# A change to a kernel

A Trainium2 kernel in raw Bass. Each change is traced through the code before it is run; then its result is given, and at the end why.

## The inputs

From the reference program:

~~~python
D_MODEL = 1024
BATCH = 1
SEQ = 256
DEPTH = 2
DEC_BATCH = 8
DEC_SEQ = 4
PAST_LEN = 2048
PAGE_SIZE = 128
N_MIXERS = 2
N_CONV_LAYERS = (DEPTH + N_MIXERS - 1) // N_MIXERS
N_RET_LAYERS = DEPTH // N_MIXERS
CONV_DIM = D_MODEL
CONV_WIDTH = 3
RET_HEADS = 4
RET_DK = D_MODEL // RET_HEADS
RET_DV = 2 * RET_DK
RET_CHUNK = 128
ROPE_BASE = 10000.0
N_MEM = 256
XA_HEADS = 4
XA_DIM = D_MODEL // XA_HEADS
XA_WIDTH = XA_HEADS * XA_DIM
N_GROUPS = 4
EXPERTS_PER_GROUP = 8
N_EXPERTS = N_GROUPS * EXPERTS_PER_GROUP
TOP_K_IN_GROUP = 2
EXPERT_FF = 256
EPS = 1e-6
CONV_MIX_W = 3 * CONV_DIM
CONV_IN = CONV_MIX_W + XA_WIDTH
CONV_OUT_IN = CONV_DIM + XA_WIDTH
RET_MIX_W = 2 * RET_HEADS * RET_DK + 2 * RET_HEADS * RET_DV
RET_IN = RET_MIX_W + XA_WIDTH
RET_OUT_IN = RET_HEADS * RET_DV + XA_WIDTH
kernel_name = 'hybrid_conv_retention_hmoe_step'
_drawn_inputs = setup_inputs
def setup_inputs(seed: int = 0) -> dict:
    key = jax.random.key(seed)
    ks = jax.random.split(key, 24)
    f32 = jnp.float32
    def nrm(k, shape, scale):
        return jax.random.normal(k, shape, f32) * scale
    return {
        'x_prompt': nrm(ks[0], (BATCH, SEQ, D_MODEL), 1.0),
        'x_sample': nrm(ks[1], (DEC_BATCH, DEC_SEQ, D_MODEL), 1.0),
        'state_conv': nrm(ks[2], (N_CONV_LAYERS, DEC_BATCH, CONV_WIDTH - 1, CONV_DIM), 1.0),
        'state_ret': nrm(ks[3], (N_RET_LAYERS, DEC_BATCH, RET_HEADS, RET_DK, RET_DV), 0.25),
        'cache_mem_k': nrm(ks[4], (DEPTH, DEC_BATCH, N_MEM, XA_HEADS, XA_DIM), 1.0),
        'cache_mem_v': nrm(ks[5], (DEPTH, DEC_BATCH, N_MEM, XA_HEADS, XA_DIM), 1.0),
        'mem_prompt': nrm(ks[6], (BATCH, N_MEM, D_MODEL), 1.0),
        'norm_mix': 1.0 + nrm(ks[7], (DEPTH, D_MODEL), 0.02),
        'norm_ffn': 1.0 + nrm(ks[8], (DEPTH, D_MODEL), 0.02),
        'mem_norm': 1.0 + nrm(ks[9], (DEPTH, D_MODEL), 0.02),
        'w_mem_kv': nrm(ks[10], (DEPTH, D_MODEL, 2 * XA_WIDTH), D_MODEL ** -0.5),
        'conv_w_in': nrm(ks[11], (N_CONV_LAYERS, D_MODEL, CONV_IN), D_MODEL ** -0.5),
        'conv_w': nrm(ks[12], (N_CONV_LAYERS, CONV_WIDTH, CONV_DIM), CONV_WIDTH ** -0.5),
        'conv_w_out': nrm(ks[13], (N_CONV_LAYERS, CONV_OUT_IN, D_MODEL), CONV_OUT_IN ** -0.5),
        'ret_w_in': nrm(ks[14], (N_RET_LAYERS, D_MODEL, RET_IN), D_MODEL ** -0.5),
        'ret_gn': 1.0 + nrm(ks[15], (N_RET_LAYERS, RET_HEADS * RET_DV), 0.02),
        'ret_w_out': nrm(ks[16], (N_RET_LAYERS, RET_OUT_IN, D_MODEL), RET_OUT_IN ** -0.5),
        'moe_w_group': nrm(ks[17], (DEPTH, D_MODEL, N_GROUPS), D_MODEL ** -0.5),
        'moe_w_router': nrm(ks[18], (DEPTH, D_MODEL, N_EXPERTS), D_MODEL ** -0.5),
        'moe_w_gate_up': nrm(ks[19], (DEPTH, N_EXPERTS, D_MODEL, 2 * EXPERT_FF), D_MODEL ** -0.5),
        'moe_w_down': nrm(ks[20], (DEPTH, N_EXPERTS, EXPERT_FF, D_MODEL), EXPERT_FF ** -0.5),
        'final_norm': 1.0 + nrm(ks[21], (D_MODEL,), 0.02),
    }
def setup_inputs(seed=0):
    import zlib
    import numpy as np
    out = dict(_drawn_inputs(seed))
    spreads = {}
    factors = {'mem_norm': 2.768, 'ret_gn': 3.099, 'final_norm': 2.752}
    for name, (base, spread) in spreads.items():
        noise = np.random.default_rng([zlib.crc32(name.encode()), seed]).standard_normal(out[name].shape)
        drawn = base * np.exp(spread * noise) if base else spread * noise
        out[name] = __import__('jax').numpy.asarray(drawn.astype(out[name].dtype))
    for name, factor in factors.items():
        out[name] = (out[name] * factor).astype(out[name].dtype)
    return out
~~~

## The kernel

This version passes the check below. Parts that the changes do not touch are left out, as marked.

~~~python
from contextlib import ExitStack
import numpy as np
import concourse.bass as bass
from concourse import mybir
F32 = mybir.dt.float32
I32 = mybir.dt.int32
U32 = mybir.dt.uint32
ALU = mybir.AluOpType
ACT = mybir.ActivationFunctionType
AX = mybir.AxisListType
P = 128
D = 1024
KD = D // P
TP, NB, NS = 256, 8, 4
TD = NB * NS
T = TP + TD
PAST = 2048
NM = 256
H = 4
DV = 512
FF = 256
NE, NG = 32, 4
EPG = NE // NG
EPS = 1e-6
SLOT = 4096
R = 7
SPILL = 6
CAP = 32
PASSES = -(-T // CAP)
# ... lines 30 to 32 left out
SPILL_DVE = {"began": 1, "selected": 2, "gated": 3, "x_out": 5, "xt_out": 7, "gates_out": 8, "silu": 9, "act": 10,
             "actT_out": 11, "rows_out": 13, "added": 21}
STEP_PE, STEP_DVE = 14, 20
BIG = 3.0e38
# ... lines 37 to 50 stand in the diff
         + [("rin", 12), ("rin", 13)]
# ... lines 52 to 55 left out
AT = {name: n for n, name in enumerate(RING)}
SPILL_AT = {("dn", (l, PACKS - 1, 1)): l for l in range(2)}
# ... lines 58 to 64 stand in the diff
        at += w
    return out, at
def parameter_columns():
    cols = [("mix0", 8), ("mix1", 8), ("ffn0", 8), ("ffn1", 8), ("mem0", 8), ("mem1", 8), ("final", 8),
# ... lines 69 to 76 left out
def build(nc, a):
    with ExitStack() as ctx:
# ... lines 79 to 81 left out
        def S(name):
            if name not in sems:
                sems[name] = ctx.enter_context(nc.semaphore(name))
            return sems[name]
# ... lines 86 to 88 left out
        xT_ = sb("xT", KD * T)
        hT_ = sb("hT", KD * T)
        small = sb("small", 96)
        arena = sb("arena", 20992)
        bank = [ctx.enter_context(nc.psum_tensor(f"bank{i}", [P, 512], F32)) for i in range(8)]
        def C(name, rows=P):
            o, w = CC[name]
            return cst[0:rows, o:o + w]
        def G(name):
            o, w = PC[name]
            return par[:, o:o + w]
        def ar(off, n):
            return arena[:, off:off + n]
        def v3(ap, k):
            return ap.rearrange("p (k t) -> p k t", k=k)
        HM1, KTO, VO, SQO, CATO, PHO, QMO = 0, 2048, 4096, 6144, 8448, 15360, 18688
        xT, hT = v3(xT_[:, :], KD), v3(hT_[:, :], KD)
        hm1 = v3(ar(HM1, KD * NM), KD)
        KT = v3(ar(KTO, 2048), 8)
        V = v3(ar(VO, 2048), 2)
        sq = v3(ar(SQO, KD * T), KD)
# ... lines 110 to 136 left out
        bn6, mv, gv = small[:, 36:48], small[:, 48:52], small[:, 52:56]
        idle = small[0:1, 62:63]
        nrm = ar(PHO + 2752, 576)
        ms, rstd = nrm[:, 0:288], nrm[:, 288:576]
        ro = [PHO]
        def rt(n, dt=F32):
# ... lines 143 to 149 stand in the diff
        gf, ng, ne, gs, es, fr = (rt(3) for _ in range(6))
        pen = v3(rt(12), 3)
        lem = rt(96).rearrange("p (b g e) -> p b g e", b=3, g=NG)
        ef, pe2, idxf = (v3(rt(6), 3) for _ in range(3))
        oh = rt(192).rearrange("p (b k e) -> p b k e", b=3, k=2)
        prod = rt(192).rearrange("p (b k e) -> p b k e", b=3, k=2)
# ... lines 156 to 174 stand in the diff
        def landed(eng, name):
            n = AT[name]
            eng.wait_ge(S(f"landed{n % R}"), 16 * (n // R + 1))
# ... lines 178 to 184 stand in the diff
            return ar(o[kind], half), ar(o[kind] + half, half)
# ... lines 186 to 191 left out
                [bank[b][:, 0:T] for b in (4, 5, 4, 5)]
# ... lines 193 to 200 stand in the diff
                l, i, part = c
                eng.wait_ge(S("gu_sum" if k == "gu" else "y_sum"), (4 if k == "gu" else 2) * (PACKS * l + i) + part + 1)
                return
            sem, v = {"kv0": ("kv_sum", 2 * (c + 1)), "kv1": ("kv_sum", 8 + 2 * (c + 1)),
# ... lines 205 to 211 left out
        def _(sp):
# ... lines 213 to 225 left out
            def spill(L):
                sp.wait_ge(S(f"npass{L}"), 1)
                more = sp.value_load(npass[0:1, L:L + 1], min_val=0, max_val=PASSES - 1)
                with sp.If(more > 0):
                    sp.wait_ge(S("y_added"), KD * PACKS * (L + 1))
                    with sp.Fori(0, more) as p:
                        with sp.Fori(0, PACKS) as i:
                            sp.wait_ge(S(f"spill_dve{L}"), p * (STEP_DVE * PACKS) + i * STEP_DVE + SPILL_DVE["began"])
                            for j in range(SPILL):
                                src = a["gu"][bass.ds(i * 4 + (L * 4 * PACKS + j), 1)] if j < 4 else \
                                    a["dn"][bass.ds(i * 2 + (L * 2 * PACKS + j - 4), 1)]
                                sp.dma_start(slot(j), src.rearrange("a p n -> p (a n)")) \
                                  .then_inc(S(f"spill_landed{L}"), 16)
                    sp.wait_ge(S(f"spilled{L}"), 1)
# ... lines 240 to 256 stand in the diff
            for name in SEQ:
# ... lines 258 to 261 left out
                if n >= R:
                    wait_used(sp, RING[n - R])
# ... lines 264 to 270 left out
        def _(pe):
            def norm_sum(name, n):
                if name in COLLECTED:
                    pe.wait_ge(S("squares_added"), COLLECTED[name] + 1)
                for k in (0, KD - 1) if name in COLLECTED else range(KD):
# ... lines 276 to 282 stand in the diff
                w = v3(landed(pe, (f"kv{i}", c)), KD)
                if c < 2:
                    for o in range(2):
                        f = (2 * mb + o) * P
                        for k in range(KD):
                            if i == 0 and j == 0 and o == 0:
                                pe.wait_ge(S("normed"), k + 1)
                            mm = pe.matmul(bank[KV_BANKS[i][j]][:, o * NM:(o + 1) * NM], w[:, k, f:f + P],
                                           src[:, k, :], start=(k == 0), stop=(k == KD - 1), skip_group_check=True)
                    mm.then_inc(S("kv_sum"), 1)
                    return
                for k in range(KD):
                    mm = pe.matmul(bank[KV_BANKS[i][j]][:, :], src[:, k, mb * P:(mb + 1) * P], w[:, k, :],
                                   start=(k == 0), stop=(k == KD - 1))
                mm.then_inc(S("kv_sum"), 1)
            def attention(i):
                pe.wait_ge(S("qmask_x"), i + 1)
                for c in range(4):
                    k2 = landed(pe, (f"kc{i}", c)).rearrange("p (b h m) -> p b h m", b=2, h=8)
                    for bi in range(2):
                        for dt in range(2):
                            for h in range(H):
                                b = 2 * c + bi
                                mm = pe.matmul(bank[0][32 * h:32 * h + 32, 0:NM],
                                               qm[:, 2 * h + dt, 32 * b:32 * b + 32], k2[:, bi, 2 * h + dt, :],
                                               start=(b == 0 and dt == 0), stop=(b == NB - 1 and dt == 1),
                                               skip_group_check=True)
# ... lines 310 to 348 left out
                for c in range(4):
# ... lines 350 to 352 left out
                    for bi in range(2):
                        for mb in range(2):
                            for h in range(H):
                                b = 2 * c + bi
                                mm = pe.matmul(bank[7][32 * h:32 * h + 32, 0:NM],
# ... lines 358 to 360 left out
                                               skip_group_check=True)
# ... lines 362 to 366 left out
            def project_out(i, kt):
                name, per = (("cout", 2), ("rout", 1))[i]
                for o in range(KD):
# ... lines 370 to 372 left out
                    if o >= 4:
                        pe.wait_ge(S("res_add"), 8 * i + o - 3)
# ... lines 375 to 418 stand in the diff
                        mm = pe.matmul(dst[n][:, :], sel[0:m, b, :], htok[b][0:m, n * 512:(n + 1) * 512],
# ... lines 420 to 460 left out
            def experts(L):
# ... lines 462 to 469 left out
                def combine(i):
# ... lines 471 to 473 left out
                    for o in range(KD):
                        if o == 1:
                            pe.wait_ge(S("actT_out"), PACKS * L + min(i + 2, PACKS))
# ... lines 477 to 483 stand in the diff
                        pe.wait_ge(S(f"npass{L}"), 1)
                        more = pe.value_load(npass[0:1, L:L + 1], min_val=0, max_val=PASSES - 1)
# ... lines 486 to 489 left out
                    for c in range(4):
# ... lines 491 to 502 stand in the diff
                    turn_gates().then_inc(S("gt_turned"), 1)
# ... lines 504 to 571 left out
            for c in range(8):
                project_in("cin", c, hT, conv_drained)
            pe.wait_ge(S("conv_out"), 8)
# ... lines 575 to 586 stand in the diff
                pe.wait_ge(S("kvar_ready"), 2 * h + half + 1)
# ... lines 588 to 606 left out
            def fold_outputs(h):
                pe.wait_ge(S("d_ocr"), h + 1)
                pe.wait_ge(S("r_std"), h + 1)
                pe.matmul(bank[4][32 * h:32 * h + 32, :], C("fold")[:, 0:TD], ocr, start=True, stop=True,
                          skip_group_check=True).then_inc(S("d_fold"), 1)
# ... lines 612 to 686 left out
            def cross_states(h):
                for f in range(2):
                    st = landed(pe, ("st", 2 * h + f)).rearrange("p (j d n) -> p j d n", j=4, d=2)
                    for dt in range(2):
                        for j in range(4):
                            b = 4 * f + j
                            pe.matmul(bank[7][32 * j:32 * j + 32, :], qm[:, 2 * h + dt, 32 * b:32 * b + 32],
                                      st[:, j, dt, :], start=(f == 0 and dt == 0), stop=(j > 0 and f == 1 and dt == 1),
                                      skip_group_check=True)
                pe.wait_ge(S("r_std"), h + 1)
                g = slice(32 * h, 32 * h + 32)
                pe.matmul(bank[7][0:TD, :], STd[g, :], vdec[g, :], start=False, stop=True,
                          skip_group_check=True).then_inc(S("d_cross"), 1)
# ... lines 700 to 729 left out
            project_in("rin", 13, hT, last_drained)
            pe.wait_ge(S("qx_out1"), 5)
            pe.wait_ge(S("d_state"), 64)
# ... lines 733 to 780 stand in the diff
                act.wait_ge(S("d_state"), 16 * h + 8 * (f + 1))
# ... lines 782 to 785 left out
            def attention(i):
                act.wait_ge(S("normed"), NORM_DONE[f"mix{i}"])
                act.activation(idle, C("eps")[0:1, :], ACT.Exp)
                for j in range(9):
# ... lines 790 to 793 left out
                    act.activation(Pm[j % 2], src[:, 0:NM], ACT.Exp, bias=nb_[:, j:j + 1], scale=1.0 / 16,
                                   accum_out=rs[:, j:j + 1]).then_inc(S("exp_done"), 1)
# ... lines 796 to 799 left out
                act.activation(od, bank[7][:, 0:NM], ACT.Copy).then_inc(S("od_out"), 1)
            def turned(i, j):
# ... lines 802 to 804 left out
                    act.wait_ge(S("pv_sum"), 4 * i + h - 1)
# ... lines 806 to 825 stand in the diff
                    act.activation(xg[:, 0:512], bank[0][:, :], ACT.Copy).then_inc(S("xg_out_a"), 1)
                def turned_out(i):
                    act.wait_ge(S("xg_turned"), 2 * PACKS * L + 2 * i + 1)
                    act.activation(xgT[:, 0:4, :], v3(bank[0][:, :], 4), ACT.Copy).then_inc(S("xt_out_a"), 1)
                picked_out(0)
                turned_out(0)
                for i in range(PACKS):
                    if i == PACKS - 1:
                        act.wait_ge(S(f"npass{L}"), 1)
                        more = act.value_load(npass[0:1, L:L + 1], min_val=0, max_val=PASSES - 1)
                    act.wait_ge(S("gu_sum"), 4 * PACKS * L + 4 * i + 4)
# ... lines 837 to 844 stand in the diff
                    act.activation(GT, bank[7][:, 0:T], ACT.Copy).then_inc(S("gt_out"), 1)
# ... lines 846 to 848 left out
                    act.activation(yo[:, 0:512], bank[5][:, :], ACT.Copy).then_inc(S("y_out_a"), 1)
# ... lines 850 to 862 left out
            for c in range(8):
# ... lines 864 to 866 left out
                act.activation(c_sb[c % 2], bank[4 * (c % 2)][:, 0:T], ACT.Copy).then_inc(S("c_out"), 1)
# ... lines 868 to 876 stand in the diff
                c = 3 * h + 1
                for q in range(2):
                    act.wait_ge(S("rin_sum"), 4 * c + q + 1)
                    act.activation(vtok[:, q, :], bank[4 + q][:, :], ACT.Copy).then_inc(S("r_vtok"), 1)
                act.wait_ge(S("rin_sum"), 4 * c + 4)
                act.activation(ocr, bank[6][:, :], ACT.Copy).then_inc(S("r_vpart"), 1)
# ... lines 883 to 915 left out
            for o in range(4):
                act.wait_ge(S("rin_sum"), 4 * 13 + o + 1)
                act.activation(qx[:, 4 + o, :], rin_banks(13)[o], ACT.Copy).then_inc(S("qx_out1"), 1)
                if o == 2:
# ... lines 920 to 926 stand in the diff
        @block.vector
        def _(dve):
            def V_(ins):
                chain(dve, "vector_chain", ins)
            def add_square(name, n, k):
                if k < 1 or k == KD - 1:
                    return
                dve.wait_ge(S("squared"), KD * NORM[name] + k + 1)
                ins = dve.tensor_tensor(sq[:, 0, 0:n], sq[:, 0, 0:n], sq[:, k, 0:n], ALU.add)
                if k < KD - 2:
                    V_(ins)
# ... lines 938 to 944 stand in the diff
                        dve.scalar_tensor_tensor(out=dst[:, k, :], in0=src[:, k, :], scalar=G(gname)[:, k:k + 1],
                                                 in1=rstd[:, 0:n], op0=ALU.mult, op1=ALU.mult) \
                           .then_inc(S("normed"), 1)
            def memory_kv():
                for j in range(4, 8):
                    dve.wait_ge(S("kv_sum"), j + 1)
                    dve.tensor_copy(V[:, j % 2, (j // 2 - 2) * 512:(j // 2 - 1) * 512], bank[j][:, :]) \
                       .then_inc(S("v_out"), 1)
            def attention(i, xo):
# ... lines 954 to 998 left out
# ... lines 999 to 1039 stand in the diff
                V_(dve.tensor_tensor(pe2, e8[:, :, 0:2], es.unsqueeze(2).to_broadcast([P, 3, 2]), ALU.mult))
                V_(dve.tensor_tensor(fr, pe2[:, :, 0], pe2[:, :, 1], ALU.add))
                V_(dve.tensor_tensor(fr, fr, gs, ALU.mult))
                V_(dve.reciprocal(fr, fr))
                V_(dve.tensor_scalar(fr, fr, 0.5, None, ALU.mult))
                V_(dve.tensor_tensor(pe2, pe2, fr.unsqueeze(2).to_broadcast([P, 3, 2]), ALU.mult))
                for k in range(2):
# ... lines 1047 to 1056 stand in the diff
                dve.tensor_copy(npass[0:1, i:i + 1], npf[0:1, :]).then_inc(S(f"npass{i}"), 1)
            def chosen_slots(e):
                return dve.tensor_tensor(onehot, C("slots").unsqueeze(1).unsqueeze(1).to_broadcast([P, 3, PK, CAP]),
# ... lines 1060 to 1070 left out
            def experts(L):
# ... lines 1072 to 1076 left out
                def picked_out(i):
                    dve.wait_ge(S("x_picked"), PACKS * L + i + 1)
                    dve.tensor_copy(xg[:, 512:1024], bank[1][:, :]).then_inc(S("xg_out_d"), 1)
                def turned_out(i):
                    dve.wait_ge(S("xg_turned"), 2 * PACKS * L + 2 * i + 2)
                    dve.tensor_copy(xgT[:, 4:8, :], v3(bank[1][:, :], 4)).then_inc(S("xt_out_d"), 1)
                def add_pack(i):
                    for o in range(KD):
# ... lines 1085 to 1090 stand in the diff
                dve.wait_ge(S("gated"), PACKS * L + 1)
# ... lines 1092 to 1183 left out
            for c in range(8):
# ... lines 1185 to 1208 left out
                dve.tensor_tensor(cat[:, c, :], y, bk[2], ALU.mult).then_inc(S("conv_out"), 1)
            dve.wait_ge(S("conv_out"), 8)
# ... lines 1211 to 1217 stand in the diff
            V_(dve.memset(qm_, 0.0))
            cos, sin = C("cos"), C("sin")
# ... lines 1220 to 1242 left out
            for h in range(H):
# ... lines 1244 to 1269 left out
                for q in range(2):
                    dve.wait_ge(S("r_oturn"), 2 * h + q + 1)
                    dst = cat[:, 4 * h:4 * h + 4, q * P:(q + 1) * P]
# ... lines 1273 to 1280 left out
            for e in range(4):
                dst = cat[:, 0:16, TP:T].rearrange("p (h e) t -> p h e t", e=4)[:, :, e, :]
# ... lines 1283 to 1288 left out
            states_out(H - 1, 3)
# ... lines 1290 to 1296 stand in the diff
        @block.gpsimd
        def _(pool):
            def store_memory():
                pool.wait_ge(S("kt_out"), 4)
                pool.dma_start(a["out_mk"][0], KT).then_inc(S("keys_stored0"), 16)
                pool.wait_ge(S("v_out"), 4)
                pool.dma_start(a["out_mv"][0].rearrange("(m p) n -> p m n", p=P), V).then_inc(S("values_stored0"), 16)
# ... lines 1304 to 1309 stand in the diff
                pool.wait_ge(S("y_added"), KD * PACKS * L + KD * PACKS)
# ... lines 1311 to 1316 left out
            pool.dma_start(a["out_cvp"], cvp).then_inc(S("conv_stored"), 16)
            pool.dma_start(a["out_cvs"], cvs).then_inc(S("conv_stored"), 16)
            pool.wait_ge(S("conv_stored"), 32)
            route(0)
# ... lines 1321 to 1327 stand in the diff
            pool.tensor_tensor(gv[:, 0:1], mv[:, 1:2], C("neghalf")[:, 0:1], ALU.pow).then_inc(S("r_pow"), 1)
            route(1)
            experts(1)
            for q in range(2):
                ks = slice(4 * q, 4 * q + 4)
                pool.wait_ge(S("normed"), NORM_DONE["final"] - 4 + 4 * q)
# ... lines 1334 to 1379 left out
    row, tok = i // TD, i % TD
# ... lines 1381 to 1386 left out
    tok = np.arange(3)[None, :] * P + i[:, None]
# ... lines 1388 to 1403 left out
    o["cout"] = tiles(x["conv_w_out"][0], 16, 2)
# ... lines 1405 to 1434 left out
    mv = r["out_mv"].reshape(2, 1, NM, H, 256)
# ... lines 1436 to 1450 left out
~~~

## The check

Each version is built for the chip and then run in the instruction-level simulator with its race detector on. The run must end, and the outputs must be finite and agree with the reference within bounds. A version can fail by a data race, a semaphore race, a deadlock, NaN or inf, wrong values, a read of memory that it has not written, or a refusal by the build. The simulator fills memory that was never written with NaN and refuses most reads of bytes that still belong to an earlier tile.

## Change 1, to the kernel above

~~~diff
--- before.py
+++ after.py
@@ -37,14 +37,14 @@
 BLK = [(0, 128), (128, 128), (256, 32)]
 LOGG = [float(np.log1p(-np.exp2(-5.0 - h))) for h in range(H)]
 SEQ_A = ([("kv0", c) for c in range(4)] + [("cin", c) for c in range(8)] + [("kc0", c) for c in range(4)]
-         + [("vc0", c) for c in range(4)] + [("cout", c) for c in range(4)] + [("kv1", c) for c in (0, 1)])
-VALUES_IN = {2: 2, 4: 3}
+         + [("vc0", c) for c in range(4)] + [("cout", c) for c in range(4)] + [("kv1", 0)])
+MEMORY_IN = {1: 1, 3: 2, 5: 3}
 def pack_sequence(l):
     out = []
     for i in range(PACKS):
         out += [("gu", (l, i, c)) for c in range(4)]
-        if l == 0 and i in VALUES_IN:
-            out.append(("kv1", VALUES_IN[i]))
+        if l == 0 and i in MEMORY_IN:
+            out.append(("kv1", MEMORY_IN[i]))
         out += [("dn", (l, i, n)) for n in range(2)]
     return out
 SEQ_B = ([x for h in range(H) for x in [("rin", 3 * h + c) for c in range(3)] + [("st", 2 * h + f) for f in range(2)]]
@@ -58,7 +58,7 @@
 def constant_columns():
     cols = [("ident", P), ("ones", P), ("tri", P), ("iota", NE), ("cos", T), ("sin", T),
             ("decay", H * 2 * P), ("dmask", TD), ("inner", H * NS), ("tail", 2 * H), ("kvm", 2 * H), ("fold", P),
-            ("neghalf", 2), ("eps", 1), ("valid", 3), ("thr", PASSES - 1), ("slots", CAP)]
+            ("neghalf", 3), ("eps", 1), ("valid", 3), ("thr", PASSES - 1), ("slots", CAP)]
     at, out = 0, {}
     for n, w in cols:
         out[n] = (at, w)
@@ -143,7 +143,8 @@
             x = ar(ro[0], n)
             ro[0] += n
             return x if dt == F32 else x.bitcast(dt)
-        rl = v3(rt(108), 3)
+        rlx = v3(rt(120), 3)
+        rl = rlx[:, :, 0:NG + NE]
         lgp, gm8, em8, e8 = (v3(rt(24), 3) for _ in range(4))
         gi8, ei8 = (v3(rt(24, U32), 3) for _ in range(2))
         g4 = v3(rt(12), 3)
@@ -156,19 +157,22 @@
         M, Gm = v3(rt(96), 3), v3(rt(96), 3)
         cmx, cgt, npf = rt(1), rt(PASSES - 1), rt(1)
         rk = v3(rt(3 * NE), 3)
-        wr_sb = rt(288)
+        wr_sb, lpart = rt(288), rt(288)
+        ms3, rstd3 = rt(3), rt(3)
         npass = small[:, 60:62].bitcast(I32)
-        ROUTE = 1408
-        assert ro[0] <= PHO + ROUTE and PHO + ROUTE + SLOT <= 20992
-        htok = [ar(CATO + 1024 * i, 1024) for i in range(3)]
-        yo = ar(CATO + 3072, 1024)
+        ROUTE = 1728
+        assert ro[0] <= PHO + ROUTE and PHO + ROUTE + 3072 <= 20992
+        XGO = CATO + 2048 + SLOT
+        htok_ = v3(ar(PHO + ROUTE, 3072), 3)
+        htok = [htok_[:, b, :] for b in range(3)]
+        yo, xg = ar(CATO, 1024), ar(CATO + 1024, 1024)
         onehot = ar(SQO, 3 * P).rearrange("p (b c s) -> p b c s", b=3, c=PK)
         gated = ar(SQO + 384, 3 * P).rearrange("p (b c s) -> p b c s", b=3, c=PK)
         onehot_m, gated_m = v3(ar(SQO, 3 * P), 3), v3(ar(SQO + 384, 3 * P), 3)
         act_, tg = ar(SQO + 768, FF), ar(SQO + 1024, FF)
         actT = v3(ar(SQO + 1280, FF), 2)
         GT = ar(SQO + (KD - 1) * T, T)
-        xgT, xg = v3(ar(CATO + 4096, 1024), KD), ar(CATO + 5120, 1024)
+        xgT = v3(ar(XGO, 1024), KD)
         xgT_x, xg_x = v3(ar(HM1, 1024), KD), ar(HM1 + 1024, 1024)
         def slot(s):
             return ring[:, s * SLOT:(s + 1) * SLOT]
@@ -178,7 +182,7 @@
             return slot(n % R)
         def beside(name):
             half = SLOT // 2
-            o = (PHO + ROUTE, KTO, PHO + ROUTE)
+            o = (CATO + 2048, KTO, CATO + 2048)
             kind = EXTRA[name]
             if kind == 3:
                 return hT_[:, 0:half], ar(HM1, half)
@@ -193,8 +197,9 @@
         counts = {}
         block = ctx.enter_context(nc.Block())
         NORM = {"mem": 0, "mix0": 1, "ffn0": 2, "mix1": 3, "ffn1": 4, "final": 5}
-        COLLECTED = {"mix0": 0, "ffn0": 1, "ffn1": 2}
-        NORM_DONE = {"mem": 16, "mix0": 24, "ffn0": 32, "mix1": 40, "ffn1": 48, "final": 56}
+        COLLECTED = {"mix0": 0}
+        SUMS = {"mem": 0, "mix0": 1, "mix1": 2, "final": 3}
+        NORM_DONE = {"mem": 16, "mix0": 24, "mix1": 32, "final": 40}
         def wait_used(eng, name):
             k, c = name
             if k in ("gu", "dn"):
@@ -240,17 +245,16 @@
             def load_beside(name):
                 l = name[1][0]
                 kind = EXTRA[name]
-                if kind < 2:
+                if kind == 1:
                     sp.wait_ge(S("dec_pv"), 4 * l + 4)
                 if kind == 1:
                     sp.wait_ge(S("keys_stored1"), 16)
                     sp.wait_ge(S("values_stored1"), 16)
                 if kind in (0, 2):
-                    sp.wait_ge(S("conv_stored"), 32)
-                    sp.wait_ge(S("normed"), NORM_DONE[f"ffn{l}"])
+                    sp.wait_ge(S("proj"), KD * (l + 1))
                 if kind == 3:
                     sp.wait_ge(S("ret_stored"), 16 * H)
-                    sp.wait_ge(S("h_turned"), 12)
+                    sp.wait_ge(S("h_turned"), 2 * KD)
                 src, dst = source(name), beside(name)
                 for q in range(2):
                     sp.dma_start(dst[q], src[:, q * (SLOT // 2):(q + 1) * (SLOT // 2)]).then_inc(S(f"beside{kind}"), 16)
@@ -276,7 +280,7 @@
                     pe.wait_ge(S("squared"), KD * NORM[name] + k + 1)
                     mm = pe.matmul(bank[7][:, 0:n], C("ones"), sq[:, k, 0:n], start=(k == 0), stop=(k == KD - 1))
                 mm.then_inc(S("sumsq"), 1)
-            KV_BANKS = ((0, 1, 2, 3, 4, 5, 6, 7), (4, 7, 0, 1, 4, 7, 4, 7))
+            KV_BANKS = ((0, 1, 2, 3, 4, 5, 6, 7), (3, 4, 4, 7, 4, 7, 4, 7))
             def memory_kv(i, j):
                 c, mb = divmod(j, 2)
                 src = (hm0, hm1)[i]
@@ -375,44 +379,69 @@
                     for k in range(kt):
                         mm = pe.matmul(bank[1 + o % 4][:, 0:T], w[:, k, :], cat[:, k, :],
                                        start=(k == 0), stop=(k == kt - 1))
-                    mm.then_inc(S("proj"), 1)
-                norm_sum(f"ffn{i}", T)
+                        if k == kt - 1:
+                            mm.then_inc(S("proj"), 1)
+                        if o and k == kt // 2:
+                            partial_logits(i, o - 1)
+                            turn_scaled(i, o - 1)
+                        if o == KD - 1 and k == 3 * kt // 4:
+                            partial_sums(i)
+                last_sums(i)
+            def partial_logits(i, k):
+                wr = v3(wr_sb, KD)
+                if k == 0:
+                    pe.wait_ge(S("router_in"), 16 * (i + 1))
+                pe.wait_ge(S("scaled"), KD * i + k + 1)
+                pe.matmul(bank[6][0:NG + NE, 0:T], wr[:, k, :], hT[:, k, :], start=(k == 0), stop=(k == KD - 2),
+                          skip_group_check=True).then_inc(S("partial"), 1)
+            def turn_scaled(i, k):
+                if k >= 2:
+                    pe.wait_ge(S("htok_out"), KD * i + k - 1)
+                for b, (t0, n) in enumerate(BLK):
+                    mm = pe.transpose(bank[5 + 2 * (k % 2)][0:n, b * P:(b + 1) * P], hT[:, k, t0:t0 + n], C("ident"))
+                mm.then_inc(S("h_turned"), 1)
+            def partial_sums(i):
+                E = NG + NE
+                pe.wait_ge(S("squares_added"), i + 2)
+                for b, (t0, n) in enumerate(BLK):
+                    pe.matmul(bank[0][0:n, 40 * b + E:40 * b + E + 1], sq[:, 0, t0:t0 + n], C("ones")[:, 0:1],
+                              start=True, stop=False, skip_group_check=True)
+                pe.wait_ge(S("partial_out"), i + 1)
+                for b, (t0, n) in enumerate(BLK):
+                    pe.matmul(bank[0][0:n, 40 * b:40 * b + E], lpart[0:E, t0:t0 + n], C("ident", E)[:, 0:E],
+                              start=True, stop=False, skip_group_check=True)
+            def last_sums(i):
+                E, k = NG + NE, KD - 1
+                wr = v3(wr_sb, KD)
+                pe.wait_ge(S("scaled"), KD * i + KD)
+                for b, (t0, n) in enumerate(BLK):
+                    mm = pe.matmul(bank[0][0:n, 40 * b:40 * b + E], hT[:, k, t0:t0 + n], wr[:, k, :],
+                                   start=False, stop=True, skip_group_check=True)
+                mm.then_inc(S("logits"), 1)
+                pe.wait_ge(S("squared"), KD * NORM[f"ffn{i}"] + KD)
+                for b, (t0, n) in enumerate(BLK):
+                    mm = pe.matmul(bank[0][0:n, 40 * b + E:40 * b + E + 1], sq[:, k, t0:t0 + n], C("ones")[:, 0:1],
+                                   start=False, stop=True, skip_group_check=True)
+                mm.then_inc(S("ffn_sums"), 1)
+                turn_scaled(i, k)
             def route(i):
-                pe.wait_ge(S("router_in"), 16 * (i + 1))
-                wr = v3(wr_sb, KD)
-                for b, (t0, n) in enumerate(BLK):
-                    for k in range(KD):
-                        if b == 0:
-                            pe.wait_ge(S("normed"), NORM_DONE[f"ffn{i}"] - KD + k + 1)
-                        mm = pe.matmul(bank[6][0:n, b * 36:b * 36 + 36], hT[:, k, t0:t0 + n], wr[:, k, :],
-                                       start=(k == 0), stop=(k == KD - 1))
-                mm.then_inc(S("logits"), 1)
-                for j in range(6):
-                    b, half = divmod(j, 2)
-                    t0, n = BLK[b]
-                    if j >= 4:
-                        pe.wait_ge(S("htok_out"), 6 * i + j - 3)
-                    for k in range(4):
-                        mm = pe.transpose(bank[j % 4][0:n, k * P:(k + 1) * P], hT[:, 4 * half + k, t0:t0 + n],
-                                          C("ident"))
-                    mm.then_inc(S("h_turned"), 1)
                 if i == 0:
                     memory_kv(1, 0)
+                pe.wait_ge(S("htok_out"), KD * (i + 1))
                 pe.wait_ge(S("chosen"), i + 1)
-                for b in range(3):
-                    for bb in range(b + 1):
-                        mm = pe.matmul(bank[5][:, b * NE:(b + 1) * NE], C("tri") if bb == b else C("ones"),
-                                       M[:, bb, :], start=(bb == 0), stop=(bb == b))
-                for bb in range(3):
-                    mm = pe.matmul(bank[5][:, 3 * NE:4 * NE], C("ones"), M[:, bb, :], start=(bb == 0), stop=(bb == 2))
+                pe.matmul(bank[5][:, 0:3 * NE], C("tri"), M, start=True, stop=False, skip_group_check=True)
+                for b in (1, 2):
+                    for bb in range(b):
+                        mm = pe.matmul(bank[5][:, b * NE:(b + 1) * NE], C("ones"), M[:, bb, :], start=False,
+                                       stop=(bb == b - 1), skip_group_check=True)
                 mm.then_inc(S("ranks"), 1)
                 if i == 0:
                     memory_kv(1, 1)
-                pe.wait_ge(S("htok_out"), 6 * (i + 1))
-                if i == 0:
-                    memory_kv(1, 2)
-                    memory_kv(1, 3)
-                    pe.wait_ge(S("kv1_out"), 4)
+            def count_chosen():
+                for bb in range(3):
+                    mm = pe.matmul(bank[5][:, 3 * NE:4 * NE], C("ones"), M[:, bb, :], start=(bb == 0), stop=(bb == 2),
+                                   skip_group_check=True)
+                mm.then_inc(S("counted"), 1)
             def picked(sel, dst):
                 for n in range(2):
                     for b, (t0, m) in enumerate(BLK):
@@ -477,7 +506,9 @@
                         if o >= 3:
                             pe.wait_ge(S("y_added"), KD * PACKS * L + KD * i + o - 2)
                         spread(o).then_inc(S("spread"), 1)
+                pe.wait_ge(S("htok_scaled"), 3 * (L + 1))
                 pick(0)
+                count_chosen()
                 turn_x(0)
                 for i in range(PACKS):
                     if i == PACKS - 1:
@@ -491,12 +522,14 @@
                         gate_up_chunk(c, gate_up_landed(L, i, c), xgT).then_inc(S("gu_sum"), 1)
                     if i + 1 < PACKS:
                         pick(i + 1)
-                    if L == 0 and i in VALUES_IN:
-                        j = 2 * VALUES_IN[i]
+                    if L == 0 and i == 0:
+                        pe.wait_ge(S("kv1_out"), 2)
+                    if L == 0 and i in MEMORY_IN:
+                        j = 2 * MEMORY_IN[i]
                         memory_kv(1, j)
                         pe.wait_ge(S("gt_out"), i)
                         memory_kv(1, j + 1)
-                        pe.wait_ge(S("values1_out"), j - 2)
+                        pe.wait_ge(S("kv1_out"), j + 2)
                     pe.wait_ge(S("gated"), PACKS * L + i + 1)
                     if i:
                         pe.wait_ge(S("gt_out"), PACKS * L + i)
@@ -575,12 +608,11 @@
             pe.wait_ge(S("qx_out0"), 8)
             attention(0)
             project_out(0, 16)
-            pe.wait_ge(S("ms_out"), 3)
             route(0)
             experts(0)
-            pe.wait_ge(S("values1_out"), 4)
+            pe.wait_ge(S("kv1_out"), 8)
             norm_sum("mix1", T)
-            pe.wait_ge(S("ms_out"), 4)
+            pe.wait_ge(S("ms_out"), 3)
             dec_t = slice(TP, T)
             def state_quad(h, n):
                 half, dt = divmod(n, 2)
@@ -733,48 +765,59 @@
             pe.wait_ge(S("d_out"), 1)
             attention(1)
             project_out(1, 24)
-            pe.wait_ge(S("ms_out"), 5)
             route(1)
             experts(1)
             norm_sum("final", T)
         @block.scalar
         def _(act):
             def squares(name, src, n, ready):
-                if NORM[name]:
-                    act.wait_ge(S("sumsq"), NORM[name])
+                if SUMS[name]:
+                    act.wait_ge(S("sumsq"), SUMS[name])
                 act.activation(idle, C("eps")[0:1, :], ACT.Sqrt)
                 for k in range(KD):
                     ready(k)
                     act.activation(sq[:, k, 0:n], src[:, k, :], ACT.Square).then_inc(S("squared"), 1)
-                act.wait_ge(S("sumsq"), NORM[name] + 1)
-                if NORM[name]:
-                    act.wait_ge(S("normed"), NORM_DONE[name] - (16 if name == "mem" else 8))
+                act.wait_ge(S("sumsq"), SUMS[name] + 1)
+                if SUMS[name]:
+                    act.wait_ge(S("normed"), NORM_DONE[name] - 8)
                 act.activation(ms[:, 0:n], bank[7][:, 0:n], ACT.Sqrt, scale=1.0 / D, bias=C("eps")) \
                    .then_inc(S("ms_out"), 1)
-                if name in ("ffn0", "ffn1"):
-                    act.activation(idle, C("eps")[0:1, :], ACT.Exp)
+            def rows_out(i, k):
+                if k == 0 and i == 0:
+                    act.wait_ge(S("conv_stored"), 32)
+                act.wait_ge(S("h_turned"), KD * i + k + 1)
+                act.activation(htok_[:, 0:2, k * P:(k + 1) * P], v3(bank[5 + 2 * (k % 2)][:, 0:2 * P], 2), ACT.Copy)
+                act.activation(htok[2][0:TD, k * P:(k + 1) * P], bank[5 + 2 * (k % 2)][0:TD, 2 * P:3 * P], ACT.Copy) \
+                   .then_inc(S("htok_out"), 1)
+            def residual_squares(i):
+                for k in range(KD):
+                    if k:
+                        rows_out(i, k - 1)
+                    if k == KD - 1:
+                        act.wait_ge(S("partial"), (KD - 1) * (i + 1))
+                        act.activation(lpart[0:NG + NE, :], bank[6][0:NG + NE, 0:T], ACT.Copy) \
+                           .then_inc(S("partial_out"), 1)
+                    act.wait_ge(S("res_add"), KD * i + k + 1)
+                    act.activation(sq[:, k, :], xT[:, k, :], ACT.Square).then_inc(S("squared"), 1)
             def memory_kv():
                 for j in range(4):
                     act.wait_ge(S("kv_sum"), j + 1)
                     act.activation(KT[:, 2 * j:2 * j + 2, :], v3(bank[j][:, :], 2), ACT.Copy).then_inc(S("kt_out"), 1)
-            def keys_ahead():
-                act.wait_ge(S("keys_stored0"), 16)
-                for j in range(4):
-                    act.wait_ge(S("kv_sum"), 8 + j + 1)
-                    act.activation(KT[:, 2 * j:2 * j + 2, :], v3(bank[(4, 7, 0, 1)[j]][:, :], 2), ACT.Copy) \
-                       .then_inc(S("kv1_out"), 1)
-                act.wait_ge(S("kv1_out"), 4)
-                act.dma_start(a["out_mk"][1], KT) \
-                    .then_inc(S("keys_stored1"), 16)
-            def values_ahead(c):
+            def memory_ahead(c):
+                if c == 0:
+                    act.wait_ge(S("keys_stored0"), 16)
                 if c == 2:
                     act.wait_ge(S("values_stored0"), 16)
-                for j in (2 * c - 4, 2 * c - 3):
-                    act.wait_ge(S("kv_sum"), 12 + j + 1)
-                    act.activation(V[:, j % 2, (j // 2) * 512:(j // 2 + 1) * 512],
-                                   bank[(4, 7)[j % 2]][:, :], ACT.Copy).then_inc(S("values1_out"), 1)
+                for j in (2 * c, 2 * c + 1):
+                    act.wait_ge(S("kv_sum"), 8 + j + 1)
+                    dst = KT[:, 2 * j:2 * j + 2, :] if c < 2 else v3(V[:, j % 2, (c - 2) * 512:(c - 1) * 512], 2)
+                    act.activation(dst, v3(bank[(3, 4, 4, 7, 4, 7, 4, 7)[j]][:, :], 2), ACT.Copy) \
+                       .then_inc(S("kv1_out"), 1)
+                if c == 1:
+                    act.wait_ge(S("kv1_out"), 4)
+                    act.dma_start(a["out_mk"][1], KT).then_inc(S("keys_stored1"), 16)
                 if c == 3:
-                    act.wait_ge(S("values1_out"), 4)
+                    act.wait_ge(S("kv1_out"), 8)
                     act.dma_start(a["out_mv"][1].rearrange("(m p) n -> p m n", p=P), V) \
                         .then_inc(S("values_stored1"), 16)
             def store_state(h, f):
@@ -806,20 +849,20 @@
                 act.activation(PT[h % 2][:, :, tb * P:(tb + 1) * P], v3(bank[3 + j % 2][:, 0:256], 2), ACT.Copy) \
                    .then_inc(S("pt_out"), 1)
             def route(i):
-                for j in range(6):
-                    b, half = divmod(j, 2)
-                    n = BLK[b][1]
-                    act.wait_ge(S("h_turned"), 6 * i + j + 1)
-                    act.activation(htok[b][0:n, half * 512:(half + 1) * 512], bank[j % 4][0:n, :], ACT.Copy) \
-                       .then_inc(S("htok_out"), 1)
+                rows_out(i, KD - 1)
+                act.wait_ge(S("htok_out"), KD * (i + 1))
+                act.wait_ge(S("rstd_tok"), i + 1)
+                for b, (t0, n) in enumerate(BLK):
+                    act.activation(htok[b][0:n, :], htok[b][0:n, :], ACT.Copy, scale=rstd3[0:n, b:b + 1]) \
+                       .then_inc(S("htok_scaled"), 1)
                 act.wait_ge(S("g_max"), i + 1)
                 for b in range(3):
                     act.activation(g4[:, b, :], rl[:, b, 0:NG], ACT.Exp, bias=ng[:, b:b + 1],
-                                   accum_out=gs[:, b:b + 1]).then_inc(S("g_exp"), 1)
+                                   scale=rstd3[:, b:b + 1], accum_out=gs[:, b:b + 1]).then_inc(S("g_exp"), 1)
                 act.wait_ge(S("e_max"), i + 1)
                 for b in range(3):
                     act.activation(e8[:, b, :], em8[:, b, :], ACT.Exp, bias=ne[:, b:b + 1],
-                                   accum_out=es[:, b:b + 1]).then_inc(S("e_exp"), 1)
+                                   scale=rstd3[:, b:b + 1], accum_out=es[:, b:b + 1]).then_inc(S("e_exp"), 1)
             def experts(L):
                 def picked_out(i):
                     act.wait_ge(S("x_picked"), PACKS * L + i + 1)
@@ -837,8 +880,8 @@
                     act.activation(tg, bank[2][:, 0:FF], ACT.Tanh, scale=0.5).then_inc(S("tanh"), 1)
                     if i + 1 < PACKS:
                         picked_out(i + 1)
-                    if L == 0 and i in VALUES_IN:
-                        values_ahead(VALUES_IN[i])
+                    if L == 0 and i in MEMORY_IN:
+                        memory_ahead(MEMORY_IN[i])
                     act.wait_ge(S("gt_turned"), PACKS * L + i + 1)
                     if i:
                         act.wait_ge(S("spread"), KD * PACKS * L + KD * i)
@@ -868,9 +911,9 @@
                 act.wait_ge(S("cin_sum"), 4 * c + 4)
                 act.activation(qx[:, c, :], bank[4 * (c % 2) + 3][:, 0:T], ACT.Copy).then_inc(S("qx_out0"), 1)
             attention(0)
-            squares("ffn0", xT, T, lambda k: act.wait_ge(S("res_add"), k + 1))
+            residual_squares(0)
             route(0)
-            keys_ahead()
+            memory_ahead(0)
             experts(0)
             squares("mix1", xT, T, lambda k: act.wait_ge(S("y_added"), KD * (PACKS - 1) + k + 1))
             for h in range(H):
@@ -920,7 +963,7 @@
                     store_state(H - 1, 0)
             store_state(H - 1, 1)
             attention(1)
-            squares("ffn1", xT, T, lambda k: act.wait_ge(S("res_add"), 8 + k + 1))
+            residual_squares(1)
             route(1)
             experts(1)
             squares("final", xT, T, lambda k: act.wait_ge(S("y_added"), KD * PACKS + KD * (PACKS - 1) + k + 1))
@@ -938,7 +981,7 @@
                 else:
                     ins.then_inc(S("squares_added"), 1)
             def norm(name, src, dests, n):
-                dve.wait_ge(S("ms_out"), NORM[name] + 1)
+                dve.wait_ge(S("ms_out"), SUMS[name] + 1)
                 V_(dve.reciprocal(rstd[:, 0:n], ms[:, 0:n]))
                 for dst, gname in dests:
                     for k in range(KD):
@@ -999,41 +1042,56 @@
                 dve.wait_ge(S("pv_out"), 4 * i + 4)
                 dve.nop().then_inc(S("cat_ready"), 1)
             def residual(i):
+                V_(dve.memset(rlx, 0.0))
+                V_(dve.memset(lgp, -BIG))
+                V_(dve.memset(ms3, 1.0))
                 for o in range(KD):
                     dve.wait_ge(S("proj"), 8 * i + o + 1)
                     dve.tensor_tensor(xT[:, o, :], xT[:, o, :], bank[1 + o % 4][:, 0:T], ALU.add) \
                        .then_inc(S("res_add"), 1)
-                    add_square(f"ffn{i}", T, o - 1)
+                    dve.wait_ge(S("res_add"), 8 * i + o + 1)
+                    dve.tensor_scalar(hT[:, o, :], xT[:, o, :], G(f"ffn{i}")[:, o:o + 1], None, ALU.mult) \
+                       .then_inc(S("scaled"), 1)
+                    add_square(f"ffn{i}", T, o)
             def route(i):
-                V_(dve.memset(rl, 0.0))
-                V_(dve.memset(lgp, -BIG))
+                E = NG + NE
+                tok = v3(bank[0][:, 0:80], 2)
                 dve.wait_ge(S("logits"), i + 1)
-                V_(dve.tensor_copy(rl[:, 0:2, :], v3(bank[6][:, 0:72], 2)))
-                V_(dve.tensor_copy(rl[0:32, 2, :], bank[6][0:32, 72:108]))
+                V_(dve.tensor_copy(rlx[:, 0:2, 0:E], tok[:, :, 0:E]))
+                V_(dve.tensor_copy(rlx[0:TD, 2, 0:E], bank[0][0:TD, 80:80 + E]))
                 V_(dve.tensor_copy(lgp[:, :, 0:NG], rl[:, :, 0:NG]))
                 for b in range(3):
                     V_(dve.max(gm8[:, b, :], lgp[:, b, :]))
                     V_(dve.max_index(gi8[:, b, :], gm8[:, b, :], lgp[:, b, :]))
-                dve.tensor_scalar(ng, gm8[:, :, 0], -1.0, None, ALU.mult).then_inc(S("g_max"), 1)
+                dve.wait_ge(S("ffn_sums"), i + 1)
+                V_(dve.tensor_scalar(ms3[:, 0:2], tok[:, :, E], 1.0 / D, EPS, ALU.mult, ALU.add))
+                dve.tensor_scalar(ms3[0:TD, 2:3], bank[0][0:TD, 80 + E:81 + E], 1.0 / D, EPS, ALU.mult, ALU.add) \
+                   .then_inc(S("ms_tok"), 1)
                 V_(dve.tensor_copy(gf, gi8[:, :, 0]))
                 V_(dve.tensor_tensor(pen, C("iota")[:, 0:NG].unsqueeze(1).to_broadcast([P, 3, NG]),
                                      gf.unsqueeze(2).to_broadcast([P, 3, NG]), ALU.is_equal))
                 V_(dve.tensor_scalar(pen, pen, -1.0, BIG, ALU.add, ALU.mult))
-                for b in range(3):
-                    V_(dve.tensor_tensor(lem[:, b], rl[:, b, NG:].rearrange("p (g e) -> p g e", g=NG),
-                                         pen[:, b, :].unsqueeze(2).to_broadcast([P, NG, EPG]), ALU.add))
+                V_(dve.tensor_tensor(lem, rl[:, :, NG:].rearrange("p b (g e) -> p b g e", g=NG),
+                                     pen.unsqueeze(3).to_broadcast([P, 3, NG, EPG]), ALU.add))
                 lemf = lem.rearrange("p b g e -> p b (g e)")
                 for b in range(3):
                     V_(dve.max(em8[:, b, :], lemf[:, b, :]))
                     V_(dve.max_index(ei8[:, b, :], em8[:, b, :], lemf[:, b, :]))
-                dve.tensor_scalar(ne, em8[:, :, 0], -1.0, None, ALU.mult).then_inc(S("e_max"), 1)
                 V_(dve.tensor_copy(ef, ei8[:, :, 0:2]))
-                for k in range(2):
-                    V_(dve.tensor_tensor(oh[:, :, k, :], C("iota").unsqueeze(1).to_broadcast([P, 3, NE]),
-                                         ef[:, :, k].unsqueeze(2).to_broadcast([P, 3, NE]), ALU.is_equal))
+                V_(dve.tensor_tensor(oh, C("iota").unsqueeze(1).unsqueeze(1).to_broadcast([P, 3, 2, NE]),
+                                     ef.unsqueeze(3).to_broadcast([P, 3, 2, NE]), ALU.is_equal))
                 V_(dve.tensor_tensor(M, oh[:, :, 0, :], oh[:, :, 1, :], ALU.add))
                 dve.tensor_tensor(M, M, C("valid").unsqueeze(2).to_broadcast([P, 3, NE]), ALU.mult) \
                    .then_inc(S("chosen"), 1)
+                dve.wait_ge(S("ranks"), i + 1)
+                V_(dve.scalar_tensor_tensor(out=rk, in0=v3(bank[5][:, 0:96], 3), scalar=1.0, in1=M,
+                                            op0=ALU.add, op1=ALU.mult))
+            def gates_known(i):
+                dve.wait_ge(S("rstd_tok"), i + 1)
+                dve.scalar_tensor_tensor(out=ng, in0=gm8[:, :, 0], scalar=-1.0, in1=rstd3, op0=ALU.mult, op1=ALU.mult) \
+                   .then_inc(S("g_max"), 1)
+                dve.scalar_tensor_tensor(out=ne, in0=em8[:, :, 0], scalar=-1.0, in1=rstd3, op0=ALU.mult, op1=ALU.mult) \
+                   .then_inc(S("e_max"), 1)
                 dve.wait_ge(S("e_exp"), 3 * i + 3)
                 dve.wait_ge(S("g_exp"), 3 * i + 3)
                 V_(dve.reciprocal(es, es))
@@ -1047,10 +1105,8 @@
                     V_(dve.tensor_tensor(prod[:, :, k, :], oh[:, :, k, :],
                                          pe2[:, :, k].unsqueeze(2).to_broadcast([P, 3, NE]), ALU.mult))
                 V_(dve.tensor_tensor(Gm, prod[:, :, 0, :], prod[:, :, 1, :], ALU.add))
-                dve.wait_ge(S("ranks"), i + 1)
-                V_(dve.scalar_tensor_tensor(out=rk, in0=v3(bank[5][:, 0:96], 3), scalar=1.0, in1=M,
-                                            op0=ALU.add, op1=ALU.mult))
             def passes_known(i):
+                dve.wait_ge(S("counted"), i + 1)
                 V_(dve.tensor_reduce(cmx[0:1, :], bank[5][0:1, 96:128], AX.X, ALU.max))
                 V_(dve.tensor_scalar(cgt[0:1, :], C("thr")[0:1, :], cmx[0:1, 0:1], None, ALU.is_lt))
                 V_(dve.tensor_reduce(npf[0:1, :], cgt[0:1, :], AX.X, ALU.add))
@@ -1085,6 +1141,7 @@
                         dve.wait_ge(S("spread"), KD * PACKS * L + KD * i + o + 1)
                         add_rows(o).then_inc(S("y_added"), 1)
                 select(0)
+                gates_known(L)
                 gates(0)
                 passes_known(L)
                 picked_out(0)
@@ -1211,7 +1268,6 @@
             dve.wait_ge(S("qx_out0"), 8)
             attention(0, 8)
             residual(0)
-            norm("ffn0", xT, ((hT, "ffn0"),), T)
             route(0)
             experts(0)
             norm("mix1", xT, ((hT, "mix1"),), T)
@@ -1290,7 +1346,6 @@
             dve.wait_ge(S("qx_out1"), 5)
             attention(1, 16)
             residual(1)
-            norm("ffn1", xT, ((hT, "ffn1"),), T)
             route(1)
             experts(1)
             norm("final", xT, ((hT, "final"),), T)
@@ -1304,6 +1359,8 @@
             def route(i):
                 pool.wait_ge(S("cat_ready"), i + 1)
                 pool.dma_start(wr_sb, a["wr"][i]).then_inc(S("router_in"), 16)
+                pool.wait_ge(S("ms_tok"), i + 1)
+                pool.tensor_tensor(rstd3, ms3, C("neghalf"), ALU.pow).then_inc(S("rstd_tok"), 1)
             def experts(L):
                 pool.wait_ge(S(f"npass{L}"), 1)
                 more = pool.value_load(npass[0:1, L:L + 1], min_val=0, max_val=PASSES - 1)
@@ -1321,7 +1378,7 @@
             experts(0)
             for h in range(H):
                 pool.wait_ge(S("r_var"), h + 1)
-                pool.tensor_tensor(gv[:, 0:2], mv[:, 1:4:2], C("neghalf"), ALU.pow).then_inc(S("r_pow"), 1)
+                pool.tensor_tensor(gv[:, 0:2], mv[:, 1:4:2], C("neghalf")[:, 0:2], ALU.pow).then_inc(S("r_pow"), 1)
                 pool.wait_ge(S("r_s1out"), 2 * h + 2)
                 pool.dma_start(a["out_rp"][h], s1).then_inc(S("ret_stored"), 16)
             pool.wait_ge(S("r_var"), H + 1)
~~~

### Trace

1. Hunks in order.
- `SEQ_A` and `MEMORY_IN`: kv1 chunks 1, 2, 3 move into packs 1, 3, 5.
- `neghalf` grows to 3 columns.
- New tiles `rlx` (3×40), `lpart`, `ms3`, `rstd3`. `ROUTE` = 1728. `htok`, `yo`, `xg`, `xgT` and the `beside` areas move.
- `COLLECTED`, `SUMS`, `NORM_DONE` drop the ffn norms. `load_beside` waits change. `KV_BANKS[1]` starts 3, 4.
- PE: `partial_logits` (bank 6), `turn_scaled` (banks 5, 7), `partial_sums` and `last_sums` (bank 0), ranks and `count_chosen` (bank 5), `kv1_out` waits.
- ACT: `rows_out`, `residual_squares`, `memory_ahead`, `rstd3` scales.
- DVE: `scaled`, `ms3`, `gates_known`, 4-D broadcasts. Pool: a `pow` into `rstd3`.

2. Space. The `rt` sizes are 120+96+48+12+18+12+96+18+192+192+192+1+8+1+96+576+6 = 1684 ≤ 1728, with `PASSES` = 9. `PHO + ROUTE + 3072` = 15360+1728+3072 = 20160 ≤ 20992. In the cat area `yo` is 8448–9472, `xg` 9472–10496, `beside` 10496–14592, `xgT` 14592–15616? `XGO` = 8448+2048+4096 = 14592, plus 1024 = 15616, which is 256 past `PHO` = 15360. It covers `rlx`, `lgp`, `gm8`, `em8`, `e8`, part of `gi8`/`ei8`. `xgT` is first written in `turned_out(0)`. On DVE that follows `gates_known(L)` and `gates(0)`; on ACT it follows the `e8` Exps. ACT writes `xgT[:, 0:4]` = 14592–15104, outside the overlap. DVE writes 15104–15616 after `gates_known` waited for `e_exp` and consumed `pe2`, on the `V_` chain. `residual(1)` sets `rlx` and `lgp` again. The overlap is in sequence.

3. Does `squares_added` count correctly? mix0 gives 1. `residual(i)` calls `add_square(name, T, o)` for k = 1..6, and k = 6 increments: 2 for ffn0, 3 for ffn1. `partial_sums(i)` waits for i+2 = 2, 3. `squared` still counts 8 per norm: ffn0 17–24, ffn1 33–40; `last_sums` waits 8·2+8 = 24 and 8·4+8 = 40. Both match.

4. Deadlock around o = 7? PE at k = 8 waits `scaled` ≥ 7, which needs `proj` 7, already issued at o = 6. `turn_scaled(0, 6)` waits `htok_out` ≥ 5; ACT gives it in `rows_out(0, 4)`, needing `h_turned` 5, issued at o = 5. At k = 12 PE waits `partial_out`; ACT at k = 7 runs `rows_out(0, 6)` (needs `h_turned` 7, issued at k = 8) and waits `partial` ≥ 7, issued just before. `squares_added` needs `squared` 23, from ACT's k = 6, which needs `res_add` 7. No cycle forms.

5. Bank 0, `partial_sums`, i = 0, E = 36. Six matmuls, in PE order, all with `start=True, stop=False`:
- sums b = 0: `bank[0][0:128, 36:37]`; b = 1: column 76, 128 partitions; b = 2: column 116, partitions 0:32.
- logits b = 0: columns 0:36; b = 1: 40:76; b = 2: 80:116, partitions 0:32.
Do six open groups survive in one bank? The Trainium skill, "PSUM — Partial Sum Buffer", states that a first matmul clears the written-bits over the whole 2 KiB bank on each quadrant it writes, and that a second open group's start makes the first group's next matmul overwrite rather than add, with no error.

6. Bits after each start. Sums b = 1 clears column 36 on all four quadrants. Sums b = 2 clears column 76 on quadrant 0. Logits b = 0 clears everything on all quadrants and sets 0:36. Logits b = 1 clears 0:36 and sets 40:76. Logits b = 2 clears quadrant 0 and sets 80:116 there. Final state: quadrant 0 has 80:116 set; quadrants 1–3 have 40:76 set. Columns 36, 76, 116 are clear everywhere.

7. `last_sums` issues `start=False`. Logits b = 0 find 0:36 clear and overwrite: the 128 tokens keep only `hT[:, 7] · wr[:, 7]`, and the `lpart` part (k = 0..6) is lost. b = 1 overwrites on partitions 0–31 and adds on 32–127. b = 2 adds. The three sums at columns 36, 76, 116 overwrite, so each holds only the `sq[:, 7]` sum, about 128 squares out of 1024. `skip_group_check=True` is on every one, so the group check is not applied. No matmul between them rewrites those columns: the k = 13..15 projections go to bank `1 + 7 % 4` = 4.

8. Consequence. `ms3` = sum/1024 + EPS is about 1/8 of the right value and positive, so `rstd3` = `ms3`^−0.5 is finite and about 2.8 times too large for every token. Rows 32–127 of column 2 keep the memset 1.0. `htok` is scaled by it, the expert inputs are 2.8 times too large, and 160 tokens are routed on one eighth of the contraction. The Exp inputs are `rstd3`·(logit − max) ≤ 0, so `gs` and `es` are ≥ 1 and finite. The results are finite and wrong in both layers.

9. Is an unordered access met earlier? Bank 5/7 reuse: `turn_scaled(k)` writes bank 5+2(k%2) after `htok_out` ≥ k−1, the second copy of `rows_out(k−2)`; the first copy precedes it on ACT's FIFO queue, and both only read the bank. `rows_out` reads block 2 on `0:TD` only, as written. Bank 6: ACT copies it after `partial` ≥ 7(i+1). Bank 0: DVE reads logits after `logits` ≥ i+1 while PE may still write the sums into columns 36/76/116 of the same bank, which first wait for `squared` ≥ 24. DVE copies columns 0:36, 40:76 and 80:116, disjoint bytes but the same bank and quadrants, and only waits `ffn_sums` later. The PSUM page counts that as a collision on the chip. This is a possible conflict, dependent on whether the detector works by bank.

10. Bank 5 ranks. PE waits `htok_out` ≥ 8 first, so the reads of turned rows are done. One `start=True` on 0:96, then adds on set bits: correct. `count_chosen` starts in bank 5 after `pick(0)`, whose wait on DVE's `select(0)` is left out; DVE's `rk` read precedes `select(0)`. `passes_known` waits `counted`.

11. `memory_kv(1, 0)` writes bank 3, last read by DVE at o = 6; `scaled` ≥ 8 has been waited for. `memory_kv(1, 1)` writes bank 4 after the same wait, which follows `res_add` 8. `kv1_out` reaches 2, 4, 6, 8 at chunks 0..3; PE waits 2, then j+2 = 4, 6, 8. `h_turned` totals 16 = `2 * KD`. `beside` kinds 0, 2 overwrite cat rows only after `proj` ≥ 8(l+1). `hT` writes by `scaled` follow `proj`, after all earlier PE readers. The line that fills `neghalf` on the host is left out. Pool's `pow` has SBUF operands only, [128, 3] each.

12. Weighing. The cleared written-bits of steps 5–8 act on every schedule and the simulator follows those bits, so the sums and most logits should come out as the k = 7 term alone. The same-bank read of step 9 is only possible, on disjoint bytes. The forecast is finite outputs outside the bounds.

Verdict before the run: it gives wrong values (chance of passing: 5 in 100).

### Result

The version failed with a data race.

~~~text
PsumBankConflict: PSUM bank conflict (core 0): DVE READ(bank0) and the earlier PE WRITE(bank0) both use PSUM bank 0, partitions 0-31, and nothing orders them: the earlier instruction is PE instruction #709 and engine DVE is only synchronized with PE instructions through #707.
Prior Instruction I-1379 :  PE Matmult out=[dt.float32@bank0_set+76:[[512, 128], [1, 1]]] in=[dt.float32@cst_set+128:[[2255, 128], [1, 1]], dt.float32@arena_set+8288:[[20992, 128], [1, 128]]] start_tensor_calc=False stop_tensor_calc=True tile_size=(128, 128) tile_position=(0, 0) 
Current Instruction I-6005 : DVE TensorCopy wait:S[logits]>=1 out=[dt.float32@arena_set+15360:[[20992, 128], [40, 2], [1, 36]]] in=[dt.float32@bank0_set:[[512, 128], [40, 2], [1, 36]]]  update:S[vector_chain]++1
  Fil
~~~

## Trying a fix

Step 9 found this conflict: the `TensorCopy` in `route(0)` waits only for `logits` >= 1 and reads bank 0, partitions 0-31, unordered with PE #709, the column 76 sum of `last_sums`; DVE is ordered through #707. Steps 5 to 7 give the cleared written-bits, mended too.

~~~diff
--- before.py
+++ after.py
@@ -406,9 +406,9 @@
                 for b, (t0, n) in enumerate(BLK):
                     pe.matmul(bank[0][0:n, 40 * b + E:40 * b + E + 1], sq[:, 0, t0:t0 + n], C("ones")[:, 0:1],
-                              start=True, stop=False, skip_group_check=True)
+                              start=(b == 0), stop=False, skip_group_check=True)
                 pe.wait_ge(S("partial_out"), i + 1)
                 for b, (t0, n) in enumerate(BLK):
                     pe.matmul(bank[0][0:n, 40 * b:40 * b + E], lpart[0:E, t0:t0 + n], C("ident", E)[:, 0:E],
-                              start=True, stop=False, skip_group_check=True)
+                              start=False, stop=False, skip_group_check=True)
             def last_sums(i):
                 E, k = NG + NE, KD - 1
@@ -1058,4 +1058,5 @@
                 tok = v3(bank[0][:, 0:80], 2)
                 dve.wait_ge(S("logits"), i + 1)
+                dve.wait_ge(S("ffn_sums"), i + 1)
                 V_(dve.tensor_copy(rlx[:, 0:2, 0:E], tok[:, :, 0:E]))
                 V_(dve.tensor_copy(rlx[0:TD, 2, 0:E], bank[0][0:TD, 80:80 + E]))
@@ -1064,5 +1065,4 @@
                     V_(dve.max(gm8[:, b, :], lgp[:, b, :]))
                     V_(dve.max_index(gi8[:, b, :], gm8[:, b, :], lgp[:, b, :]))
-                dve.wait_ge(S("ffn_sums"), i + 1)
                 V_(dve.tensor_scalar(ms3[:, 0:2], tok[:, :, E], 1.0 / D, EPS, ALU.mult, ALU.add))
                 dve.tensor_scalar(ms3[0:TD, 2:3], bank[0][0:TD, 80 + E:81 + E], 1.0 / D, EPS, ALU.mult, ALU.add) \
~~~

All DVE reads of bank 0 now follow `ffn_sums`, which the last sum raises, and PE reaches it without needing DVE's route. The first sum spans all four quadrants, so one start clears the bank's bits; the other five openings overwrite disjoint columns, and `last_sums` adds. No count or space changes. The remaining risk is a conflict that the stop in layer 0 hid, in bank 5, the moved tiles or the expert packs, partly in left-out lines. A pass is likelier than not. Chance of passing: 72 in 100.

The patched version passed the check.

The run confirms that, with the `ffn_sums` wait above the first copy and one `start=True` in bank 0, no conflict is reported and the outputs agree; the version was not run on a chip. It cures the race. The moved wait and the `start` lines were not run apart, so no run shows that the `start` lines are necessary; their need rests on the written-bit rule of step 5. Given up is the overlap of the copies, `max` and `max_index` with the last sums. Sums in a bank other than the logits' might keep it.

## Why change 1 failed

The deciding rule is in the Trainium skill's "PSUM — Partial Sum Buffer": two engines must be ordered per bank and quadrant, not per address. That page reports a collision error and mostly wrong reads, so a chip is harmed whenever the two overlap in time. Before the change, `logits` sat on PE's last matmul into bank 6 ahead of DVE's copies, and the sums of squares went to bank 7.

The cleared written-bits of steps 5–7 break that page's other rule: of groups open at once in one bank and quadrant, only the first may start. The old router finished each block's group before the next one started. The passing version lacks this fault; its wrong values were not run alone.

The trace in hindsight. Step 9 found the pair, then called it "a possible conflict, dependent on whether the detector works by bank". Step 12 ranked it as "only possible, on disjoint bytes". Both leave open whether disjoint columns might excuse the access. The verdict therefore named wrong values, where the run stopped first at the data race.

The PSUM page that step 9 cites measures collisions on disjoint columns of one bank. The missing order is fixed in the code: `logits` is incremented before three further `bank[0]` matmuls, and no wait before DVE's copy covers them. It holds on every schedule and is met in `route(0)`, while the wrong values of steps 5–8 would show only at the final comparison.

The bit tracing in steps 6–7 recounts correctly.

To carry over. When a change packs two results into one PSUM bank with separate semaphores, check that each reader's wait covers every TensorE write to that bank and quadrant that could run alongside the read, whatever the columns. Rank such a missing order above wrong values that only the final comparison would show.
